# A change to a kernel

A Trainium2 kernel in raw Bass. Each change is traced through the code before it is run; then its result is given, and at the end why.

## The inputs

From the reference program:

~~~python
D_MODEL = 1024
BATCH = 1
SEQ = 256
DEPTH = 4
N_MIXERS = 3
EPS = 1e-6
N_NORMS = 6
D_FF = 2816
CONV_W = 3
ATT_HEADS = 16
ATT_HD = 64
DILATION_PAIRS = ((128, 1), (512, 4), (2048, 16))
N_GROUPS = len(DILATION_PAIRS)
ATT_BLOCK = 128
ROPE_THETA = 500000.0
ROT_DIM = ATT_HD // 4
ML_HEADS = 4
ML_DQK = 128
ML_DV = D_MODEL // ML_HEADS
ML_CHUNK = 64
ML_PROJ = 2 * ML_HEADS * ML_DQK + 2 * ML_HEADS * ML_DV + 2 * ML_HEADS
N_CONV_LAYERS = (DEPTH + 2) // 3
N_ATTN_LAYERS = (DEPTH + 1) // 3
N_MLSTM_LAYERS = DEPTH // 3
kernel_name = "hybrid_conv_dilattn_mlstm_macaron"
_drawn_inputs = setup_inputs
def setup_inputs(seed: int = 0) -> dict:
    key = jax.random.key(seed)
    ks = jax.random.split(key, 18)
    D = D_MODEL
    def w(k, shape, fan_in):
        return jax.random.normal(k, shape, jnp.float32) * fan_in ** -0.5
    return {
        "x": jax.random.normal(ks[0], (BATCH, SEQ, D), jnp.float32),
        "norm_g": 1.0 + 0.05 * jax.random.normal(ks[1], (DEPTH, N_NORMS, D), jnp.float32),
        "ffn1_wg": w(ks[2], (DEPTH, D, D_FF), D),
        "ffn1_wu": w(ks[3], (DEPTH, D, D_FF), D),
        "ffn1_wd": w(ks[4], (DEPTH, D_FF, D), D_FF),
        "ffn2_wg": w(ks[5], (DEPTH, D, D_FF), D),
        "ffn2_wu": w(ks[6], (DEPTH, D, D_FF), D),
        "ffn2_wd": w(ks[7], (DEPTH, D_FF, D), D_FF),
        "conv_w_in": w(ks[8], (N_CONV_LAYERS, D, 3 * D), D),
        "conv_k": w(ks[9], (N_CONV_LAYERS, CONV_W, D), CONV_W),
        "conv_w_out": w(ks[10], (N_CONV_LAYERS, D, D), D),
        "attn_w_in": w(ks[11], (N_ATTN_LAYERS, D, N_GROUPS * 3 * ATT_HEADS * ATT_HD), D),
        "attn_w_out": w(ks[12], (N_ATTN_LAYERS, ATT_HEADS * ATT_HD, D), ATT_HEADS * ATT_HD),
        "mlstm_w_in": w(ks[13], (N_MLSTM_LAYERS, D, ML_PROJ), D),
        "mlstm_b_i": 0.01 * jax.random.normal(ks[14], (N_MLSTM_LAYERS, ML_HEADS), jnp.float32),
        "mlstm_b_f": jnp.linspace(3.0, 6.0, ML_HEADS, dtype=jnp.float32)[None, :]
                     + 0.01 * jax.random.normal(ks[15], (N_MLSTM_LAYERS, ML_HEADS), jnp.float32),
        "mlstm_w_out": w(ks[16], (N_MLSTM_LAYERS, ML_HEADS * ML_DV, D), ML_HEADS * ML_DV),
    }
def setup_inputs(seed=0):
    import zlib
    import numpy as np
    out = dict(_drawn_inputs(seed))
    spreads = {}
    factors = {'mlstm_b_i': 56.402}
    for name, (base, spread) in spreads.items():
        noise = np.random.default_rng([zlib.crc32(name.encode()), seed]).standard_normal(out[name].shape)
        drawn = base * np.exp(spread * noise) if base else spread * noise
        out[name] = __import__('jax').numpy.asarray(drawn.astype(out[name].dtype))
    for name, factor in factors.items():
        out[name] = (out[name] * factor).astype(out[name].dtype)
    return out
~~~

## The kernel

This version passes the check below. Parts that the changes do not touch are left out, as marked.

~~~python
from contextlib import ExitStack
import concourse.bass as bass
from concourse import mybir
F32 = mybir.dt.float32
F32R = mybir.dt.float32r
ALU = mybir.AluOpType
ACT = mybir.ActivationFunctionType
P = 128
D = 1024
SEQ = 256
TILES = SEQ // P
DEPTH = 4
D_FF = 2816
EPS = 1e-6
KD = D // P
CHUNK = 256
CHUNKS = D_FF // CHUNK
FT = CHUNK // P
PIECE = 2048
RAW = 3
RING = 6
CONV_W = 3
CONV_STEPS = D // 256
GROUPS = ((128, 1), (512, 4), (2048, 16))
NG = len(GROUPS)
HD = 64
ROT = HD // 4
# ... lines 28 to 30 left out
NH = 4
# ... lines 32 to 36 left out
FFN_PIECES = 3 * CHUNKS
OUT_PIECES = 4
CONV_PIECES = 3 * CONV_STEPS + OUT_PIECES
ATT_PIECES = QUARTERS * QP + OUT_PIECES
ML_PIECES = 12 + OUT_PIECES
LAYER_KINDS = ("conv", "att", "ml", "conv")
KINDS = [k for mixer in LAYER_KINDS for k in ("ffn", mixer, "ffn")]
COUNT = {"ffn": FFN_PIECES, "conv": CONV_PIECES, "att": ATT_PIECES, "ml": ML_PIECES}
BASE = [sum(COUNT[k] for k in KINDS[:n]) for n in range(len(KINDS) + 1)]
PIECES = BASE[-1]
SUBLAYERS = len(KINDS)
# ... lines 48 to 53 stand in the diff
        def sb(name, shape, dt=F32):
            return ctx.enter_context(nc.sbuf_tensor(name, shape, dt))
        def sem(name):
            return ctx.enter_context(nc.semaphore(name))
        ps = ctx.enter_context(nc.psum_tensor("ps", [P, 8, 512], F32))
        raw = sb("raw", [P, RAW, PIECE])
        w_high = sb("w_high", [P, RING, PIECE], F32R)
        w_low = sb("w_low", [P, RING, PIECE], F32R)
        x = sb("x", [P, TILES, D])
        xn = sb("xn", [P, TILES, D])
        gain = sb("gain", [P, 2, D])
# ... lines 65 to 70 left out
        xT_high = sb("xT_high", [P, KD, SEQ], F32R)
        xT_low = sb("xT_low", [P, KD, SEQ], F32R)
        ident = sb("ident", [P, P])
# ... lines 74 to 89 left out
        conv_kT = sb("conv_kT", [P, 2, CONV_W, KD])
# ... lines 91 to 99 left out
        oT_hi = sb("oT_hi", [P, KD, SEQ], F32R)
        oT_lo = sb("oT_lo", [P, KD, SEQ], F32R)
        silu = from_region([TILES, CHUNK])
        h = from_region([TILES, CHUNK])
        hT_hi = sb("hT_hi", [P, TILES, CHUNK], F32R)
        hT_lo = sb("hT_lo", [P, TILES, CHUNK], F32R)
        loaded = sem("loaded")
        raw_landed = [sem(f"raw_landed{n}") for n in range(RAW)]
        piece_high = sem("piece_high")
        piece_split = sem("piece_split")
        piece_used = sem("piece_used")
        y_ready = sem("y_ready")
        y_mean = sem("y_mean")
# ... lines 113 to 121 left out
        xT_split = sem("xT_split")
        gain_landed = sem("gain_landed")
        consts_set = sem("consts_set")
        gu_ready = sem("gu_ready")
        silu_done = sem("silu_done")
        h_ready = sem("h_ready")
        hT_in_psum = sem("hT_in_psum")
        hT_high_done = sem("hT_high_done")
        hT_split = sem("hT_split")
        oT_high_done = sem("oT_high_done")
        oT_split = sem("oT_split")
        c_copied = sem("c_copied")
        pads_zeroed = sem("pads_zeroed")
        cu_ready = sem("cu_ready")
        tap_done = sem("tap_done")
        conv_ready = sem("conv_ready")
# ... lines 138 to 177 left out
        CONSTS = 16 * 10
        used[0] = 0
        c_sb = from_region([2, SEQ])
        cu = from_region([2, SEQ + 2])
# ... lines 182 to 222 left out
        def w_of(sub):
            return BASE[sub]
        def ffn_no(sub):
            return KINDS[:sub].count("ffn")
        def conv_no(sub):
            return KINDS[:sub].count("conv")
# ... lines 229 to 236 stand in the diff
                base[:, (n % 2) * 384 + P:(n % 2) * 384 + 3 * P]
        block = ctx.enter_context(nc.Block())
        @block.sync
        def _(sp):
            for t in range(TILES):
                sp.dma_start(x[:, t, :], x_in[t * P:(t + 1) * P, :]).then_inc(loaded, 16)
            for n in range(RAW):
                sp.dma_start(raw[:, n, :], stream[n]).then_inc(raw_landed[n], 16)
            with sp.Fori(1, PIECES // RAW) as turn:
                for n in range(RAW):
                    sp.wait_ge(piece_split, RAW * turn + n - RAW + 1)
                    sp.dma_start(raw[:, n, :], stream[RAW * turn + n]).then_inc(raw_landed[n], 16)
# ... lines 249 to 256 left out
        def _(pe):
            def products(acc, lh, ll, rh, rl, start, stop):
                nc.tensor.matmul(acc, lh, rh, start=start, stop=False)
                nc.tensor.matmul(acc, lh, rl, start=False, stop=False)
                return nc.tensor.matmul(acc, ll, rh, start=False, stop=stop)
            def weights_ready(p):
                pe.wait_ge(piece_split, p + 1)
            def transpose_x(joint, t):
                pe.wait_ge(xn_ready, TILES * joint + t + 1)
                if joint == 0 and t == 0:
                    pe.wait_ge(loaded, CONSTS)
                for b in range(2):
                    if t == 1:
# ... lines 270 to 313 stand in the diff
                        last.then_inc(piece_used, 1)
# ... lines 315 to 341 stand in the diff
                for t in range(TILES):
                    tok = slice(t * P, (t + 1) * P)
# ... lines 344 to 364 stand in the diff
                for k in range(KD):
                    tok, cols = slice(t * P, (t + 1) * P), slice(k * 256, (k + 1) * 256)
                    last = products(acc, xT_high[:, k, tok], xT_low[:, k, tok], w_high[:, slot, cols],
                                    w_low[:, slot, cols], k == 0, k == KD - 1)
                return last
# ... lines 370 to 383 stand in the diff
                for t in range(TILES):
                    transpose_x(sub, t)
                    x_ready(sub, t)
# ... lines 387 to 406 left out
                def attend(quarter, qs):
# ... lines 408 to 424 left out
                    def times_v(hh):
                        pe.wait_ge(pT_done, QH * quarter + hh + 1)
                        cols = slice(hh * HD, (hh + 1) * HD)
                        rows = slice(hh % 2 * HD, hh % 2 * HD + HD)
                        bank = 6 + hh // 2
# ... lines 430 to 541 left out
        def _(act):
# ... lines 543 to 551 left out
            def high(p, turn=0):
                if p >= PIECES:
                    return
                act.wait_ge(raw_landed[p % RAW], 16 * (p // RAW + 1) + 32 * turn)
                if p >= RING:
                    act.wait_ge(piece_used, p - RING + 1 + RING * turn)
                nc.scalar.activation(w_high[:, p % RING, :], raw[:, p % RAW, :], ACT.Copy).then_inc(piece_high, 1)
            def square_y(joint, t):
                if t == 0:
                    act.wait_ge(y_ready, joint)
                else:
                    act.wait_ge(piece_used, BASE[joint])
                y = ps[:, Y_BANK + 2 * t:Y_BANK + 2 * t + 2, :].rearrange("p a b -> p (a b)")
                nc.scalar.activation(xn[:, t, :], y, ACT.Square, scale=1.0 / 32,
                                     accum_out=mean_y[:, t:t + 1]).then_inc(y_mean, 1)
            def square_x(joint, t):
                if joint:
                    act.wait_ge(x_updated, TILES * (joint - 1) + t + 1)
                else:
                    act.wait_ge(loaded, CONSTS)
                nc.scalar.activation(xn[:, t, :], x[:, t, :], ACT.Square, scale=1.0 / 32,
                                     accum_out=mean_x[:, t:t + 1]).then_inc(x_mean, 1)
            def xT(joint, t):
# ... lines 575 to 646 stand in the diff
                    def copy_out(i, t):
                        p = w0 + QP * qs + i
                        if t == 0:
                            act.wait_ge(proj_ready, QP * quarter + i + 1)
                        else:
                            act.wait_ge(piece_used, p + 1 + 3 * RING * turn)
                        to = v[:, i // 3, t, :] if i % 3 == 2 else qk[:, i % 2, t, :]
                        nc.scalar.activation(to, ps[:, (2 * i + t) % 4, 0:256], ACT.Copy).then_inc(proj_copied, 1)
                    def copy_qkT(i, t):
                        act.wait_ge(qkT_in_psum, 4 * NG * quarter + 2 * (i // 3 * 2 + i % 3) + t + 1)
                        to = (kT if i % 3 else qT)[:, i // 3, :, t * P:(t + 1) * P]
                        nc.scalar.activation(to, ps[:, 4 + t, 0:2 * P].rearrange("p (j c) -> p j c", j=2),
                                             ACT.Copy).then_inc(qkT_done, 1)
# ... lines 660 to 690 left out
            def mlstm(sub):
# ... lines 692 to 730 left out
                for n in range(NH):
# ... lines 732 to 734 left out
                    high(w0 + 4 + n + 5)
                    if n:
                        copy_aT(n - 1)
                for n in range(NH):
# ... lines 739 to 741 left out
                    high(w0 + 8 + n + 5)
                    if n:
# ... lines 744 to 760 stand in the diff
            nc.vector.memset(ones[:, :], 1.0).then_inc(consts_set, 1)
            def low(p, turn=0):
                if p >= PIECES:
                    return
                dve.wait_ge(piece_high, p + 1 + RING * turn)
                nc.vector.tensor_tensor(w_low[:, p % RING, :], raw[:, p % RAW, :], w_high[:, p % RING, :],
                                        ALU.subtract).then_inc(piece_split, 1)
            def update_x(joint, t):
                n = TILES * (joint - 1) + t + 1
                dve.wait_ge(y_rstd, n)
                dve.wait_ge(gain_landed, 16 * min(1 + 2 * joint, 2 * SUBLAYERS))
                y = ps[:, Y_BANK + 2 * t:Y_BANK + 2 * t + 2, :].rearrange("p a b -> p (a b)")
                nc.vector.scalar_tensor_tensor(out=xn[:, t, :], in0=y, scalar=rstd_y[:, t:t + 1], in1=gain[:, 0, :],
                                               op0=ALU.mult, op1=ALU.mult).then_inc(y_scaled, 1)
                dve.wait_ge(y_scaled, n)
                scale = 0.5 if KINDS[joint - 1] == "ffn" else 1.0
                nc.vector.scalar_tensor_tensor(out=x[:, t, :], in0=xn[:, t, :], scalar=scale, in1=x[:, t, :],
                                               op0=ALU.mult, op1=ALU.add).then_inc(x_updated, 1)
            def pre_norm(joint, t):
                dve.wait_ge(x_rstd, TILES * joint + t + 1)
                if joint == 0:
                    dve.wait_ge(gain_landed, 16)
                nc.vector.scalar_tensor_tensor(out=xn[:, t, :], in0=x[:, t, :], scalar=rstd_x[:, t:t + 1],
                                               in1=gain[:, 1, :], op0=ALU.mult, op1=ALU.mult).then_inc(xn_ready, 1)
            def xT(joint, t):
                for b in range(2):
# ... lines 787 to 877 stand in the diff
                    n = 2 * (i // 3 * 2 + i % 3) + t
                    dve.wait_ge(proj_copied, 2 * QP * quarter + 2 * i + t + 1)
# ... lines 880 to 884 left out
                    nc.vector.tensor_tensor(by_cos, q[:, :, 0:ROT], cos, ALU.mult)
                    nc.vector.tensor_tensor(by_sin, q[:, :, 0:ROT], sin, ALU.mult).then_inc(rope_products, 1)
                    dve.wait_ge(rope_products, 4 * NG * quarter + n + 1)
                    half = ROT // 2
# ... lines 889 to 914 left out
                def o_low(quarter, j):
                    dve.wait_ge(oT_high_done, o0 + 2 * quarter + j + 1)
                    at = bass.ds(2 * quarter + j, 1)
# ... lines 918 to 929 left out
            def mlstm(sub):
                w0, o0 = w_of(sub), ot_before(sub)
# ... lines 932 to 934 left out
                for t in range(TILES):
                    step = nc.vector.tensor_tensor(gates[:, t, :], ps[:, 6, t * 2 * NH:(t + 1) * 2 * NH],
# ... lines 937 to 1005 left out
                def o_low(n):
                    dve.wait_ge(oT_high_done, o0 + n + 1)
                    nc.vector.tensor_tensor(oT_lo[:, 2 * n:2 * n + 2, :].rearrange("p a b -> p (a b)"),
                                            ps[:, 4 + n % 2, :], oT_hi[:, 2 * n:2 * n + 2, :].rearrange("p a b -> p (a b)"),
                                            ALU.subtract).then_inc(oT_split, 1)
                for n in range(NH):
                    a_of(n)
                    low(w0 + 9 + n)
                for n in range(NH):
                    gated_h(n)
                    low(w0 + 13 + n)
                    if n:
# ... lines 1018 to 1033 stand in the diff
            steps = [0]
            def rstd(to, mean, n, arrived, value, done):
                pool.wait_ge(arrived, value)
                nc.gpsimd.tensor_scalar(mean_eps[:, n:n + 1], mean, EPS, None, ALU.add).then_inc(eps_added, 1)
                steps[0] += 1
                pool.wait_ge(eps_added, steps[0])
                nc.gpsimd.tensor_tensor(to, mean_eps[:, n:n + 1], minus_half[:, :], ALU.pow).then_inc(done, 1)
            def of_y(joint, t):
                rstd(rstd_y[:, t:t + 1], mean_y[:, t:t + 1], t, y_mean, TILES * (joint - 1) + t + 1, y_rstd)
# ... lines 1043 to 1054 stand in the diff
    stream = np.empty((PIECES, P, PIECE), np.float32)
    def columns(m, c, n):
# ... lines 1057 to 1063 stand in the diff
        done[kind] += 1
        if kind == "ffn":
# ... lines 1066 to 1077 stand in the diff
                    stream[p + 3 * s + part] = columns(w["conv_w_in"][n], third * D + 256 * s, 256).reshape(P, PIECE)
            put_out(p + 3 * CONV_STEPS, w["conv_w_out"][n])
        elif kind == "att":
            for quarter in range(QUARTERS):
                for i in range(QP):
                    stream[p + QP * quarter + i] = columns(w["attn_w_in"][n], i * D + 256 * quarter, 256).reshape(P, PIECE)
# ... lines 1084 to 1118 left out
~~~

## The check

Each version is built for the chip and then run in the instruction-level simulator with its race detector on. The run must end, and the outputs must be finite and agree with the reference within bounds. A version can fail by a data race, a semaphore race, a deadlock, NaN or inf, wrong values, a read of memory that it has not written, or a refusal by the build. The simulator fills memory that was never written with NaN and refuses most reads of bytes that still belong to an earlier tile.

## Change 1, to the kernel above

~~~diff
--- before.py
+++ after.py
@@ -48,6 +48,10 @@
 GU_BANK = 0
 T_BANK = 2
 Y_BANK = 4
+def gate_up_piece(c):
+    return {0: 0, 1: 2, 2: 6, CHUNKS - 1: 3 * CHUNKS - 3}.get(c, 3 * c - 1)
+def down_piece(c):
+    return {0: 4, 1: 5, CHUNKS - 2: 3 * CHUNKS - 4, CHUNKS - 1: 3 * CHUNKS - 1}.get(c, 3 * c + 4)
 def build(nc, x_in, gains, stream, gate_w, gate_b, conv_k, ident_in, rope_in, att_mask_in, ml_mask_in,
           tri_in, out):
     with ExitStack() as ctx:
@@ -229,8 +233,15 @@
         OT = {"ffn": 0, "conv": CONV_STEPS, "att": 2 * QUARTERS, "ml": NH}
         def ot_before(sub):
             return sum(OT[k] for k in KINDS[:sub])
-        def interleaved(joint):
-            return joint == 0 or KINDS[joint - 1] == "ffn"
+        HALF_STEPS = 2 * CHUNKS
+        def half_step(n):
+            return {1: (1, 0), 2: (0, 1)}.get(n, (n // 2, n % 2))
+        def after_ffn(joint):
+            return joint > 0 and KINDS[joint - 1] == "ffn"
+        def before_ffn(joint):
+            return joint < SUBLAYERS and KINDS[joint] == "ffn"
+        def xT_bank(joint, t, b):
+            return (Y_BANK if t and before_ffn(joint) else T_BANK) + b
         def masked_row(n, t):
             base = xn[:, n // 2, :]
             return base[:, (n % 2) * 384:(n % 2) * 384 + P] if t == 0 else \
@@ -270,44 +281,47 @@
                         pe.wait_ge(xT_split, 4 * joint + b + 1)
                     for k in range(4):
                         f = (4 * b + k) * P
-                        last = nc.tensor.transpose(ps[:, T_BANK + b, k * P:(k + 1) * P], xn[:, t, f:f + P], ident[:, :])
+                        last = nc.tensor.transpose(ps[:, xT_bank(joint, t, b), k * P:(k + 1) * P], xn[:, t, f:f + P], ident[:, :])
                     last.then_inc(xT_in_psum, 1)
-            def x_ready(joint, t):
-                pe.wait_ge(xT_split, 4 * joint + 2 * t + 2)
+            def x_ready(joint, t, half=1):
+                pe.wait_ge(xT_split, 4 * joint + 2 * t + half + 1)
             def ffn(sub):
-                f, w0 = ffn_no(sub), w_of(sub)
-                def gate_up(c, cs, t, turn):
-                    first = 3 * cs - 1 if cs else 0
-                    for half in range(2):
-                        p = w0 + first + half
+                h0, w0 = HALF_STEPS * ffn_no(sub), w_of(sub)
+                def gate_up(cs, t, buf, turn, halves=(0, 1), first_x=False, meanwhile=None):
+                    for half in halves:
+                        p = w0 + gate_up_piece(cs) + half
                         slot = p % RING
                         weights_ready(p + RING * turn)
+                        if first_x:
+                            x_ready(sub, t, half)
                         for k4 in range(4):
                             k = 4 * half + k4
                             tok = slice(t * P, (t + 1) * P)
                             cols = slice(k4 * 512, (k4 + 1) * 512)
-                            last = products(ps[:, GU_BANK + t, :], xT_high[:, k, tok], xT_low[:, k, tok],
+                            last = products(ps[:, GU_BANK + buf, :], xT_high[:, k, tok], xT_low[:, k, tok],
                                             w_high[:, slot, cols], w_low[:, slot, cols], k == 0, k == KD - 1)
+                            if meanwhile and k == meanwhile[0]:
+                                meanwhile[1]()
                         if t == 1:
                             last.then_inc(piece_used, 1)
                     if t == 0:
                         last.then_inc(gu_ready, 1)
-                def transpose_h(c, t):
-                    pe.wait_ge(h_ready, 2 * CHUNKS * f + 2 * c + t + 1)
+                def transpose_h(n, buf):
+                    pe.wait_ge(h_ready, h0 + n + 1)
                     for j in range(FT):
-                        last = nc.tensor.transpose(ps[:, T_BANK + t, j * P:(j + 1) * P], h[:, t, j * P:(j + 1) * P],
+                        last = nc.tensor.transpose(ps[:, T_BANK + buf, j * P:(j + 1) * P], h[:, buf, j * P:(j + 1) * P],
                                                    ident[:, :])
                     last.then_inc(hT_in_psum, 1)
-                def down(c, cs, t, turn):
-                    p = w0 + 3 * (cs + 1) + 1 if cs < CHUNKS - 1 else w0 + FFN_PIECES - 1
+                def down(n, cs, t, buf, turn):
+                    p = w0 + down_piece(cs)
                     slot = p % RING
                     weights_ready(p + RING * turn)
-                    pe.wait_ge(hT_split, 2 * CHUNKS * f + 2 * c + t + 1)
+                    pe.wait_ge(hT_split, h0 + n + 1)
                     for half in range(2):
                         for j in range(FT):
                             cols = slice(j * D + half * 512, j * D + half * 512 + 512)
-                            last = products(ps[:, Y_BANK + 2 * t + half, :], hT_hi[:, t, j * P:(j + 1) * P],
-                                            hT_lo[:, t, j * P:(j + 1) * P], w_high[:, slot, cols],
+                            last = products(ps[:, Y_BANK + 2 * t + half, :], hT_hi[:, buf, j * P:(j + 1) * P],
+                                            hT_lo[:, buf, j * P:(j + 1) * P], w_high[:, slot, cols],
                                             w_low[:, slot, cols], cs == 0 and j == 0,
                                             cs == CHUNKS - 1 and j == FT - 1)
                     if t == 1:
@@ -315,27 +329,52 @@
                     elif cs == CHUNKS - 1:
                         last.then_inc(y_ready, 1)
                 def chunk(c, cs, turn):
-                    gate_up(c, cs, 0, turn)
-                    transpose_h(c - 1, 1)
-                    down(c - 1, cs - 1, 0, turn)
-                    gate_up(c, cs, 1, turn)
-                    transpose_h(c, 0)
-                    down(c - 1, cs - 1, 1, turn)
+                    gate_up(cs, 0, 0, turn)
+                    transpose_h(2 * c - 1, 1)
+                    down(2 * c - 2, cs - 1, 0, 0, turn)
+                    gate_up(cs, 1, 1, turn)
+                    transpose_h(2 * c, 0)
+                    down(2 * c - 1, cs - 1, 1, 1, turn)
+                def first(n, step):
+                    c, t = half_step(n)
+                    if step == "down":
+                        down(n, c, t, n % 2, 0)
+                    elif step == "turn":
+                        transpose_h(n, n % 2)
+                    else:
+                        gate_up(c, t, n % 2, 0, first_x=n in (0, 2),
+                                meanwhile=(5, lambda: transpose_x(sub, 1)) if n == 1 else None)
                 transpose_x(sub, 0)
-                x_ready(sub, 0)
-                gate_up(0, 0, 0, 0)
-                transpose_x(sub, 1)
-                x_ready(sub, 1)
-                gate_up(0, 0, 1, 0)
-                transpose_h(0, 0)
-                chunk(1, 1, 0)
-                with pe.Fori(0, (CHUNKS - 3) // 2) as turn:
-                    chunk(2 * turn + 2, 2, turn)
+                first(0, "gate_up")
+                first(1, "gate_up")
+                first(0, "turn")
+                first(2, "gate_up")
+                first(1, "turn")
+                first(0, "down")
+                first(3, "gate_up")
+                first(2, "turn")
+                first(1, "down")
+                first(4, "gate_up")
+                first(3, "turn")
+                first(2, "down")
+                first(3, "down")
+                first(5, "gate_up")
+                first(4, "turn")
+                with pe.Fori(0, (CHUNKS - 5) // 2) as turn:
                     chunk(2 * turn + 3, 3, turn)
-                chunk(CHUNKS - 1, CHUNKS - 1, 0)
-                transpose_h(CHUNKS - 1, 1)
-                down(CHUNKS - 1, CHUNKS - 1, 0, 0)
-                down(CHUNKS - 1, CHUNKS - 1, 1, 0)
+                    chunk(2 * turn + 4, 4, turn)
+                chunk(CHUNKS - 2, CHUNKS - 2, 0)
+                end = CHUNKS - 1
+                gate_up(end, 0, 0, 0)
+                transpose_h(2 * end - 1, 1)
+                down(2 * end - 2, end - 1, 0, 0, 0)
+                down(2 * end - 1, end - 1, 1, 1, 0)
+                transpose_h(2 * end, 0)
+                gate_up(end, 1, 1, 0, halves=(0,))
+                down(2 * end, end, 0, 0, 0)
+                gate_up(end, 1, 1, 0, halves=(1,))
+                transpose_h(2 * end + 1, 1)
+                down(2 * end + 1, end, 1, 1, 0)
             def project_out(sub):
                 p0 = w_of(sub + 1) - OUT_PIECES
                 pe.wait_ge(oT_split, ot_before(sub + 1))
@@ -344,21 +383,20 @@
                     for q in range(OUT_PIECES):
                         slot = (p0 + q) % RING
                         weights_ready(p0 + q)
-                        for k in range(KD):
-                            cols = slice(k * 256, (k + 1) * 256)
-                            last = products(ps[:, Y_BANK + 2 * t + q // 2, q % 2 * 256:q % 2 * 256 + 256],
-                                            oT_hi[:, k, tok], oT_lo[:, k, tok], w_high[:, slot, cols],
-                                            w_low[:, slot, cols], k == 0, k == KD - 1)
+                        for k4 in range(4):
+                            k, cols = 4 * (q % 2) + k4, slice(k4 * 512, (k4 + 1) * 512)
+                            last = products(ps[:, Y_BANK + 2 * t + q // 2, :], oT_hi[:, k, tok], oT_lo[:, k, tok],
+                                            w_high[:, slot, cols], w_low[:, slot, cols], k == 0, k == KD - 1)
                         if t == 1:
                             last.then_inc(piece_used, 1)
                     if t == 0:
                         last.then_inc(y_ready, 1)
-            def features_first(slot, bank, turned=False):
+            def features_first(slot, bank, lo=0, hi=SEQ):
                 for j in range(2):
                     for k in range(KD):
                         cols = slice(k * 256 + j * P, k * 256 + (j + 1) * P)
-                        last = products(ps[:, bank, j * SEQ:(j + 1) * SEQ], w_high[:, slot, cols],
-                                        w_low[:, slot, cols], xT_high[:, k, :], xT_low[:, k, :],
+                        last = products(ps[:, bank, j * SEQ + lo:j * SEQ + hi], w_high[:, slot, cols],
+                                        w_low[:, slot, cols], xT_high[:, k, lo:hi], xT_low[:, k, lo:hi],
                                         k == 0, k == KD - 1)
                 return last
             def tokens_first(slot, acc, t):
@@ -370,14 +408,21 @@
             def conv(sub):
                 w0 = w_of(sub)
                 for t in range(TILES):
-                    transpose_x(sub, t)
+                    if t == 0:
+                        transpose_x(sub, 0)
                     x_ready(sub, t)
-                with pe.Fori(0, CONV_STEPS // 2) as turn:
-                    for s in range(2):
-                        for part in range(3):
-                            p = w0 + 3 * s + part
-                            weights_ready(p + RING * turn)
-                            features_first(p % RING, 4 * s + part).then_inc(piece_used, 1)
+                    for part in range(3):
+                        weights_ready(w0 + part)
+                        last = features_first((w0 + part) % RING, 4 + part, t * P, (t + 1) * P)
+                        if t == 1:
+                            last.then_inc(piece_used, 1)
+                    if t == 0:
+                        transpose_x(sub, 1)
+                for s in range(1, CONV_STEPS):
+                    for part in range(3):
+                        p = w0 + 3 * s + part
+                        weights_ready(p)
+                        features_first(p % RING, 4 * ((s + 1) % 2) + part).then_inc(piece_used, 1)
                 project_out(sub)
             def attention(sub):
                 w0 = w_of(sub)
@@ -575,72 +620,100 @@
                 for b in range(2):
                     act.wait_ge(xT_in_psum, 4 * joint + 2 * t + b + 1)
                     nc.scalar.activation(xT_high[:, 4 * b:4 * b + 4, t * P:(t + 1) * P],
-                                         ps[:, T_BANK + b, :].rearrange("p (k c) -> p k c", k=4),
+                                         ps[:, xT_bank(joint, t, b), :].rearrange("p (k c) -> p k c", k=4),
                                          ACT.Copy).then_inc(xT_high_done, 1)
-            def joint_part(joint, between):
-                if interleaved(joint):
-                    if joint:
-                        for t in range(TILES):
-                            square_y(joint, t)
-                    if joint < SUBLAYERS:
-                        for t in range(TILES):
-                            square_x(joint, t)
-                        for t in range(TILES):
-                            xT(joint, t)
+            def silu_of(sub, n, cs, t, buf, turn=0):
+                if t == 0:
+                    act.wait_ge(gu_ready, CHUNKS * ffn_no(sub) + cs + 1 + 2 * turn)
                 else:
-                    for t in range(TILES):
-                        square_y(joint, t)
-                        square_x(joint, t)
-                        xT(joint, t)
-                        if t == 0:
-                            between()
+                    act.wait_ge(piece_used, w_of(sub) + gate_up_piece(cs) + 2 + RING * turn)
+                nc.scalar.activation(silu[:, buf, :], ps[:, GU_BANK + buf, 0:CHUNK], ACT.Silu).then_inc(silu_done, 1)
+            def hT(sub, n, buf):
+                act.wait_ge(hT_in_psum, HALF_STEPS * ffn_no(sub) + n + 1)
+                nc.scalar.activation(hT_hi[:, buf, :], ps[:, T_BANK + buf, 0:CHUNK], ACT.Copy).then_inc(hT_high_done, 1)
+            def joint_part(joint):
+                w0, last = w_of(joint), HALF_STEPS - 1
+                if joint:
+                    square_y(joint, 0)
+                if after_ffn(joint):
+                    silu_of(joint - 1, last, CHUNKS - 1, 1, 1)
+                elif joint:
+                    high(w0 + 2)
                 if joint < SUBLAYERS:
-                    act.dma_start(gain[:, 0, :], gains[2 * joint + 1].partition_broadcast(P)).then_inc(gain_landed, 16)
-                    if joint + 1 < SUBLAYERS:
-                        act.dma_start(gain[:, 1, :], gains[2 * joint + 2].partition_broadcast(P)).then_inc(gain_landed, 16)
+                    square_x(joint, 0)
+                if joint == 0:
+                    square_x(joint, 1)
+                    high(0)
+                elif after_ffn(joint):
+                    hT(joint - 1, last, 1)
+                else:
+                    high(w0 + 3)
+                if joint < SUBLAYERS:
+                    xT(joint, 0)
+                if joint == 0:
+                    for p in range(1, 4):
+                        high(p)
+                elif after_ffn(joint):
+                    high(w0 + 3)
+                if joint:
+                    square_y(joint, 1)
+                if joint == SUBLAYERS:
+                    return
+                if joint:
+                    square_x(joint, 1)
+                if before_ffn(joint):
+                    silu_of(joint, 0, 0, 0, 0)
+                xT(joint, 1)
+                act.dma_start(gain[:, 0, :], gains[2 * joint + 1].partition_broadcast(P)).then_inc(gain_landed, 16)
+                if joint + 1 < SUBLAYERS:
+                    act.dma_start(gain[:, 1, :], gains[2 * joint + 2].partition_broadcast(P)).then_inc(gain_landed, 16)
             def ffn(sub):
-                f, w0 = ffn_no(sub), w_of(sub)
-                def silu_of(c, t):
-                    if t == 0:
-                        act.wait_ge(gu_ready, CHUNKS * f + c + 1)
-                    else:
-                        act.wait_ge(piece_used, w0 + (2 if isinstance(c, int) and c == 0 else 3 * c + 1))
-                    nc.scalar.activation(silu[:, t, :], ps[:, GU_BANK + t, 0:CHUNK], ACT.Silu).then_inc(silu_done, 1)
-                def hT(c, t):
-                    act.wait_ge(hT_in_psum, 2 * CHUNKS * f + 2 * c + t + 1)
-                    nc.scalar.activation(hT_hi[:, t, :], ps[:, T_BANK + t, 0:CHUNK], ACT.Copy).then_inc(hT_high_done, 1)
+                w0 = w_of(sub)
+                def first(n):
+                    silu_of(sub, n, *half_step(n), n % 2)
                 def chunk(c, cs, turn):
                     p = w0 + 3 * cs + 2
-                    silu_of(c - 1, 1)
+                    silu_of(sub, 2 * c - 1, cs - 1, 1, 1, turn)
                     high(p, turn)
-                    hT(c - 1, 1)
+                    hT(sub, 2 * c - 1, 1)
                     high(p + 1, turn)
-                    silu_of(c, 0)
+                    silu_of(sub, 2 * c, cs, 0, 0, turn)
                     high(p + 2, turn)
-                    hT(c, 0)
-                silu_of(0, 0)
-                hT(0, 0)
-                chunk(1, 1, 0)
-                with act.Fori(0, (CHUNKS - 3) // 2) as turn:
-                    chunk(2 * turn + 2, 2, turn)
+                    hT(sub, 2 * c, 0)
+                hT(sub, 0, 0)
+                first(1)
+                high(w0 + 4)
+                hT(sub, 1, 1)
+                first(2)
+                high(w0 + 5)
+                high(w0 + 6)
+                hT(sub, 2, 0)
+                first(3)
+                high(w0 + 7)
+                high(w0 + 8)
+                hT(sub, 3, 1)
+                first(4)
+                high(w0 + 9)
+                hT(sub, 4, 0)
+                high(w0 + 10)
+                with act.Fori(0, (CHUNKS - 5) // 2) as turn:
                     chunk(2 * turn + 3, 3, turn)
+                    chunk(2 * turn + 4, 4, turn)
+                chunk(CHUNKS - 2, CHUNKS - 2, 0)
                 chunk(CHUNKS - 1, CHUNKS - 1, 0)
-                silu_of(CHUNKS - 1, 1)
                 high(w0 + FFN_PIECES + 2)
-                hT(CHUNKS - 1, 1)
-                high(w0 + FFN_PIECES + 3)
             def conv(sub):
                 w0, n0 = w_of(sub), CONV_STEPS * conv_no(sub)
-                with act.Fori(0, CONV_STEPS // 2) as turn:
-                    for s in range(2):
-                        p = w0 + 3 * s
-                        act.wait_ge(piece_used, p + 1 + RING * turn)
-                        nc.scalar.activation(c_sb.rearrange("p a b -> p (a b)"), ps[:, 4 * s, :], ACT.Copy).then_inc(c_copied, 1)
-                        high(p + 5, turn)
-                        high(p + 6, turn)
-                        high(p + 7, turn)
-                        act.wait_ge(conv_ready, n0 + s + 1 + 2 * turn)
-                        nc.scalar.activation(oT_hi[:, bass.ds(4 * turn + 2 * s, 2), :], z, ACT.Copy).then_inc(oT_high_done, 1)
+                for s in range(CONV_STEPS):
+                    p = w0 + 3 * s
+                    act.wait_ge(piece_used, p + 1)
+                    nc.scalar.activation(c_sb.rearrange("p a b -> p (a b)"), ps[:, 4 * ((s + 1) % 2), :],
+                                         ACT.Copy).then_inc(c_copied, 1)
+                    high(p + 5)
+                    high(p + 6)
+                    high(p + 7)
+                    act.wait_ge(conv_ready, n0 + s + 1)
+                    nc.scalar.activation(oT_hi[:, 2 * s:2 * s + 2, :], z, ACT.Copy).then_inc(oT_high_done, 1)
             def attention(sub):
                 w0 = w_of(sub)
                 def project(quarter, qs, turn):
@@ -744,17 +817,14 @@
                         o_high(n - 1)
                 o_high(NH - 1)
             program = {"ffn": ffn, "conv": conv, "att": attention, "ml": mlstm}
-            act.wait_ge(loaded, CONSTS)
-            for p in range(4):
-                high(p)
             for sub, kind in enumerate(KINDS):
-                w0 = w_of(sub)
-                after_ffn = sub == 0 or KINDS[sub - 1] == "ffn"
-                joint_part(sub, lambda: high(w0 + 1))
-                for p in range(4 if after_ffn else 2, 5):
-                    high(w0 + p)
+                joint_part(sub)
+                if kind != "ffn":
+                    high(w_of(sub) + 4)
                 program[kind](sub)
-            joint_part(SUBLAYERS, None)
+                if kind != "ffn":
+                    high(w_of(sub + 1) + 1)
+            joint_part(SUBLAYERS)
         @block.vector
         def _(dve):
             nc.vector.memset(minus_half[:, :], -0.5).then_inc(consts_set, 1)
@@ -787,91 +857,115 @@
                     dve.wait_ge(xT_high_done, 4 * joint + 2 * t + b + 1)
                     cols = slice(t * P, (t + 1) * P)
                     nc.vector.tensor_tensor(xT_low[:, 4 * b:4 * b + 4, cols],
-                                            ps[:, T_BANK + b, :].rearrange("p (k c) -> p k c", k=4),
+                                            ps[:, xT_bank(joint, t, b), :].rearrange("p (k c) -> p k c", k=4),
                                             xT_high[:, 4 * b:4 * b + 4, cols], ALU.subtract).then_inc(xT_split, 1)
-            def joint_part(joint, between):
-                if interleaved(joint):
-                    if joint:
-                        for t in range(TILES):
-                            update_x(joint, t)
-                    if joint < SUBLAYERS:
-                        for t in range(TILES):
-                            pre_norm(joint, t)
-                            xT(joint, t)
-                else:
-                    for t in range(TILES):
-                        update_x(joint, t)
-                        pre_norm(joint, t)
-                        xT(joint, t)
-                        if t == 0:
-                            between()
+            def times_up(sub, n, buf):
+                dve.wait_ge(silu_done, HALF_STEPS * ffn_no(sub) + n + 1)
+                nc.vector.tensor_tensor(h[:, buf, :], silu[:, buf, :], ps[:, GU_BANK + buf, CHUNK:2 * CHUNK],
+                                        ALU.mult).then_inc(h_ready, 1)
+            def hT(sub, n, buf):
+                dve.wait_ge(hT_high_done, HALF_STEPS * ffn_no(sub) + n + 1)
+                nc.vector.tensor_tensor(hT_lo[:, buf, :], ps[:, T_BANK + buf, 0:CHUNK], hT_hi[:, buf, :],
+                                        ALU.subtract).then_inc(hT_split, 1)
+            def joint_part(joint):
+                w0, last = w_of(joint), HALF_STEPS - 1
+                if joint:
+                    update_x(joint, 0)
+                if after_ffn(joint):
+                    times_up(joint - 1, last, 1)
+                    hT(joint - 1, last, 1)
+                if joint < SUBLAYERS:
+                    pre_norm(joint, 0)
+                    if joint == 0:
+                        low(0)
+                    xT(joint, 0)
+                if joint == 0:
+                    low(1)
+                elif not after_ffn(joint):
+                    low(w0 + 2)
+                if joint:
+                    update_x(joint, 1)
+                if joint == SUBLAYERS:
+                    return
+                if joint == 0:
+                    pre_norm(joint, 1)
+                    low(2)
+                low(w0 + 3)
+                if before_ffn(joint):
+                    times_up(joint, 0, 0)
+                if joint:
+                    pre_norm(joint, 1)
+                xT(joint, 1)
             def ffn(sub):
-                f, w0 = ffn_no(sub), w_of(sub)
-                def times_up(c, t):
-                    dve.wait_ge(silu_done, 2 * CHUNKS * f + 2 * c + t + 1)
-                    nc.vector.tensor_tensor(h[:, t, :], silu[:, t, :], ps[:, GU_BANK + t, CHUNK:2 * CHUNK],
-                                            ALU.mult).then_inc(h_ready, 1)
-                def hT(c, t):
-                    dve.wait_ge(hT_high_done, 2 * CHUNKS * f + 2 * c + t + 1)
-                    nc.vector.tensor_tensor(hT_lo[:, t, :], ps[:, T_BANK + t, 0:CHUNK], hT_hi[:, t, :],
-                                            ALU.subtract).then_inc(hT_split, 1)
+                w0 = w_of(sub)
                 def chunk(c, cs, turn):
                     p = w0 + 3 * cs + 2
-                    times_up(c - 1, 1)
+                    times_up(sub, 2 * c - 1, 1)
                     low(p, turn)
-                    hT(c - 1, 1)
+                    hT(sub, 2 * c - 1, 1)
                     low(p + 1, turn)
-                    times_up(c, 0)
+                    times_up(sub, 2 * c, 0)
                     low(p + 2, turn)
-                    hT(c, 0)
-                times_up(0, 0)
-                hT(0, 0)
-                chunk(1, 1, 0)
-                with dve.Fori(0, (CHUNKS - 3) // 2) as turn:
-                    chunk(2 * turn + 2, 2, turn)
+                    hT(sub, 2 * c, 0)
+                hT(sub, 0, 0)
+                times_up(sub, 1, 1)
+                low(w0 + 4)
+                hT(sub, 1, 1)
+                times_up(sub, 2, 0)
+                low(w0 + 5)
+                low(w0 + 6)
+                hT(sub, 2, 0)
+                times_up(sub, 3, 1)
+                low(w0 + 7)
+                low(w0 + 8)
+                hT(sub, 3, 1)
+                times_up(sub, 4, 0)
+                low(w0 + 9)
+                hT(sub, 4, 0)
+                low(w0 + 10)
+                with dve.Fori(0, (CHUNKS - 5) // 2) as turn:
                     chunk(2 * turn + 3, 3, turn)
+                    chunk(2 * turn + 4, 4, turn)
+                chunk(CHUNKS - 2, CHUNKS - 2, 0)
                 chunk(CHUNKS - 1, CHUNKS - 1, 0)
-                times_up(CHUNKS - 1, 1)
                 low(w0 + FFN_PIECES + 2)
-                hT(CHUNKS - 1, 1)
-                low(w0 + FFN_PIECES + 3)
             def conv(sub):
                 w0, layer = w_of(sub), conv_no(sub)
                 n0, o0 = CONV_STEPS * layer, ot_before(sub)
                 nc.vector.memset(cu[:, :, 0:2], 0.0).then_inc(pads_zeroed, 1)
                 dve.wait_ge(pads_zeroed, layer + 1)
-                with dve.Fori(0, CONV_STEPS // 2) as turn:
-                    for s in range(2):
-                        p, n = w0 + 3 * s, n0 + s + 2 * turn
-                        low(p + 5, turn)
-                        dve.wait_ge(c_copied, n + 1)
-                        dve.wait_ge(piece_used, p + 2 + RING * turn)
-                        nc.vector.tensor_tensor(cu[:, :, 2:SEQ + 2], c_sb,
-                                                ps[:, 4 * s + 1, :].rearrange("p (j c) -> p j c", j=2),
-                                                ALU.mult).then_inc(cu_ready, 1)
-                        dve.wait_ge(cu_ready, n + 1)
-                        taps = 2 * CONV_W * n
-                        for j in range(CONV_W):
-                            for e in range(2):
-                                k = conv_kT[:, layer, j, bass.ds(4 * turn + 2 * s + e, 1)]
-                                shifted = cu[:, e, CONV_W - 1 - j:CONV_W - 1 - j + SEQ]
-                                if j == 0:
-                                    tap = nc.vector.tensor_scalar(z[:, e, :], shifted, k, None, ALU.mult)
-                                else:
-                                    dve.wait_ge(tap_done, taps + 2 * (j - 1) + e + 1)
-                                    tap = nc.vector.scalar_tensor_tensor(out=z[:, e, :], in0=shifted, scalar=k,
-                                                                         in1=z[:, e, :], op0=ALU.mult, op1=ALU.add)
-                                tap.then_inc(tap_done, 1)
-                        low(p + 6, turn)
-                        dve.wait_ge(piece_used, p + 3 + RING * turn)
-                        dve.wait_ge(tap_done, taps + 2 * CONV_W)
-                        nc.vector.tensor_tensor(z, z, ps[:, 4 * s + 2, :].rearrange("p (j c) -> p j c", j=2),
-                                                ALU.mult).then_inc(conv_ready, 1)
-                        low(p + 7, turn)
-                        dve.wait_ge(oT_high_done, o0 + s + 1 + 2 * turn)
-                        block_at = bass.ds(4 * turn + 2 * s, 2)
-                        nc.vector.tensor_tensor(oT_lo[:, block_at, :], z, oT_hi[:, block_at, :],
-                                                ALU.subtract).then_inc(oT_split, 1)
+                for s in range(CONV_STEPS):
+                    p, n, bank = w0 + 3 * s, n0 + s, 4 * ((s + 1) % 2)
+                    low(p + 5)
+                    dve.wait_ge(c_copied, n + 1)
+                    dve.wait_ge(piece_used, p + 2)
+                    nc.vector.tensor_tensor(cu[:, :, 2:SEQ + 2], c_sb,
+                                            ps[:, bank + 1, :].rearrange("p (j c) -> p j c", j=2),
+                                            ALU.mult).then_inc(cu_ready, 1)
+                    dve.wait_ge(cu_ready, n + 1)
+                    taps = 2 * CONV_W * n
+                    for j in range(CONV_W):
+                        for e in range(2):
+                            k = conv_kT[:, layer, j, 2 * s + e:2 * s + e + 1]
+                            shifted = cu[:, e, CONV_W - 1 - j:CONV_W - 1 - j + SEQ]
+                            if j == 0:
+                                tap = nc.vector.tensor_scalar(z[:, e, :], shifted, k, None, ALU.mult)
+                            else:
+                                dve.wait_ge(tap_done, taps + 2 * (j - 1) + e + 1)
+                                tap = nc.vector.scalar_tensor_tensor(out=z[:, e, :], in0=shifted, scalar=k,
+                                                                     in1=z[:, e, :], op0=ALU.mult, op1=ALU.add)
+                            tap.then_inc(tap_done, 1)
+                    low(p + 6)
+                    dve.wait_ge(piece_used, p + 3)
+                    dve.wait_ge(tap_done, taps + 2 * CONV_W)
+                    nc.vector.tensor_tensor(z, z, ps[:, bank + 2, :].rearrange("p (j c) -> p j c", j=2),
+                                            ALU.mult).then_inc(conv_ready, 1)
+                    if s + 1 < CONV_STEPS:
+                        low(p + 7)
+                    dve.wait_ge(oT_high_done, o0 + s + 1)
+                    nc.vector.tensor_tensor(oT_lo[:, 2 * s:2 * s + 2, :], z, oT_hi[:, 2 * s:2 * s + 2, :],
+                                            ALU.subtract).then_inc(oT_split, 1)
+                low(p + 7)
             def attention(sub):
                 w0, o0 = w_of(sub), ot_before(sub)
                 def rotate(quarter, i, t):
@@ -1018,16 +1112,14 @@
                         o_low(n - 1)
                 o_low(NH - 1)
             program = {"ffn": ffn, "conv": conv, "att": attention, "ml": mlstm}
-            for p in range(4):
-                low(p)
             for sub, kind in enumerate(KINDS):
-                w0 = w_of(sub)
-                after_ffn = sub == 0 or KINDS[sub - 1] == "ffn"
-                joint_part(sub, lambda: low(w0 + 1))
-                for p in range(4 if after_ffn else 2, 5):
-                    low(w0 + p)
+                joint_part(sub)
+                if kind != "ffn":
+                    low(w_of(sub) + 4)
                 program[kind](sub)
-            joint_part(SUBLAYERS, None)
+                if kind != "ffn":
+                    low(w_of(sub + 1) + 1)
+            joint_part(SUBLAYERS)
         @block.gpsimd
         def _(pool):
             pool.wait_ge(consts_set, 1)
@@ -1043,12 +1135,11 @@
             def of_x(joint, t):
                 rstd(rstd_x[:, t:t + 1], mean_x[:, t:t + 1], TILES + t, x_mean, TILES * joint + t + 1, x_rstd)
             for joint in range(SUBLAYERS + 1):
-                order = [(of_y, 0), (of_y, 1), (of_x, 0), (of_x, 1)] if interleaved(joint) else \
-                    [(of_y, 0), (of_x, 0), (of_y, 1), (of_x, 1)]
-                for of, t in order:
-                    if of is of_y and joint == 0 or of is of_x and joint == SUBLAYERS:
-                        continue
-                    of(joint, t)
+                for t in range(TILES):
+                    if joint:
+                        of_y(joint, t)
+                    if joint < SUBLAYERS:
+                        of_x(joint, t)
 def lay_out(inputs):
     import numpy as np
     w = {k: np.asarray(v) for k, v in inputs.items()}
@@ -1057,7 +1148,7 @@
         return m[:, c:c + n].reshape(KD, P, n).transpose(1, 0, 2)
     def put_out(p, m):
         for q in range(OUT_PIECES):
-            stream[p + q] = columns(m, 256 * q, 256).reshape(P, PIECE)
+            stream[p + q] = columns(m, 512 * (q // 2), 512)[:, 4 * (q % 2):4 * (q % 2) + 4].reshape(P, PIECE)
     done = {"ffn": 0, "conv": 0, "att": 0, "ml": 0}
     for sub, kind in enumerate(KINDS):
         p, n = BASE[sub], done[kind]
@@ -1066,12 +1157,11 @@
             name = "ffn1" if sub % 3 == 0 else "ffn2"
             wg, wu, wd = (w[f"{name}_{s}"][sub // 3] for s in ("wg", "wu", "wd"))
             for c in range(CHUNKS):
-                at = p + (3 * c - 1 if c else 0)
+                at = p + gate_up_piece(c)
                 both = np.stack([columns(wg, c * CHUNK, CHUNK), columns(wu, c * CHUNK, CHUNK)], axis=2)
                 for half in range(2):
                     stream[at + half] = both[:, 4 * half:4 * half + 4].reshape(P, PIECE)
-                at = p + (3 * (c + 1) + 1 if c < CHUNKS - 1 else FFN_PIECES - 1)
-                stream[at] = wd[c * CHUNK:(c + 1) * CHUNK].reshape(FT, P, D).transpose(1, 0, 2).reshape(P, PIECE)
+                stream[p + down_piece(c)] = wd[c * CHUNK:(c + 1) * CHUNK].reshape(FT, P, D).transpose(1, 0, 2).reshape(P, PIECE)
         elif kind == "conv":
             for s in range(CONV_STEPS):
                 for part, third in enumerate((1, 2, 0)):
~~~

### Trace

1. The hunks in order:
   - New piece maps `gate_up_piece` and `down_piece`.
   - Helpers `half_step` and `xT_bank`; the latter moves tile 1's transposes to banks 4,5 before an ffn.
   - PE `transpose_x`, `x_ready` and the ffn order: GU banks 0,1, T banks 2,3, Y banks 4 to 7; `piece_used`, `gu_ready`, `h_ready`, `hT_split`.
   - `project_out` pieces become 512 columns wide.
   - PE `conv` is unrolled, with step 0 split by token tile.
   - ACT and DVE `joint_part`, ffn and conv are reordered, and their drivers change.
   - Pool takes one order for all joints.
   - `lay_out` follows the new maps.

2. Do the maps cover 0..32 once? Gate/up pairs start at 0, 2, 6, 8, 11, 14, 17, 20, 23, 26, 30. Down pieces are 4, 5, 10, 13, 16, 19, 22, 25, 28, 29, 32. Every number appears once, and `lay_out` uses the same functions.

3. Does PE release pieces in number order?
   - The prologue releases 0,1 (n=2), 2,3 (n=3), 4, 5 (downs 2 and 3), then 6,7 (n=5).
   - The loop has (11-5)//2 = 3 trips. Trip 0 releases 8,9,10 and 11,12,13; trip 2 ends at 25. `chunk(9)` releases 26,27,28.
   - The tail releases 29, 30, 31, 32.
   - Adding `RING * turn` to pieces 8, 10, 11, 13 gives 14, 16, 17, 19, which match chunks 5 and 6. The order holds.

4. ACT's wait in the loop is `gate_up_piece(cs) + 2 + RING * turn` with cs-1 = 2 on trip 0, which is 8: right. On trip 1 it is 14, while chunk 4's pair is released at 13. Can the extra count hang? Count 14 is `down(7, ...)` in chunk 4. It needs `hT_split` for n=7, which ACT and DVE finish in chunk 4, and the preceding `transpose_h(8)` needs `times_up(8)`, also in chunk 4. ACT only waits longer than needed. With cs-1 = 3 the wait is 10, then 16, both exact.

5. GU and h buffers. Gate_up n=2 follows `first(0, "turn")`, which waits `h_ready` 1. n=3 follows turn 1, n=4 follows turn 2, n=5 follows turn 3, n=6 follows turn 4. In the tail n=21 follows `transpose_h(19)`. Each waits for `times_up(n-2)`, so bank and h reuse are ordered.

6. Highs and lows. The ffn prologue does 4 to 10, chunk 3 does 11,12,13, and chunk 10 does 32,33,34 before 35. `joint_part` then does the next `w0 + 3`. High 35 needs piece 29 used; `down(19)` releases it before `transpose_h(20)`. No gap or repeat appears, and DVE keeps the same order.

7. Does the ffn-to-joint junction stop? `y_ready` comes from `down(20)`, so ACT's `square_y(joint, 0)` and DVE's `update_x(joint, 0)` can run. The last silu waits for count w+32, which the second half of the tail gate_up gives. Then the last `times_up`, `transpose_h(21)`, `hT` and `down(21)` follow. For joint 0, ACT's `high(0)` to `high(3)` meet DVE's lows, and PE's n=0 gives `gu_ready` before n=1 needs `xn_ready` 2. No cycle found.

8. Tile 1's x transposes before an ffn use banks 4,5. Old readers of y tile 0 are `square_y(joint, 0)` and `update_x(joint, 0)`; the latter precedes `pre_norm(joint, 1)` on DVE, whose `xn_ready` PE awaits. The new write of banks 4,5 is `down(0)`, after n=2, which with `first_x` waits `xT_split` 4*joint+4. Both sides are closed.

9. Conv step 0. After `transpose_x(sub, 0)` PE does `x_ready(sub, 0)`, a wait for `xT_split` at 4*joint+2. It then runs `features_first(..., 4 + part, t * P, (t + 1) * P)` for parts 0,1,2: banks 4, 5 and 6. Y tile 0 is in banks 4,5 and y tile 1 is `Y_BANK + 2*1`, banks 6,7. Is y tile 1 already consumed when part 2 writes bank 6?
   - DVE `joint_part(1)`: `update_x(1, 0)`, last `times_up` and `hT`, `pre_norm(1, 0)`, `xT(1, 0)`, and only afterwards `update_x(1, 1)`, whose first instruction reads banks 6,7.
   - ACT: `xT(1, 0)`, `high(w0 + 3)`, then `square_y(1, 1)`, also reading banks 6,7.
   - Count 4*joint+2 is reached at `xT(1, 0)`, before both reads.

10. Could another PE wait cover it? `weights_ready(w0 + 2)` needs the split of piece w0+2. DVE made that with `low(w0 + FFN_PIECES + 2)` at the end of the preceding ffn, before this joint. `xn_ready` for tile 0 is also before `update_x(1, 1)`. The covering waits, `transpose_x(sub, 1)` and `x_ready(sub, 1)`, come only after all three parts of t=0. In the other direction, `square_y(1, 1)` waits `piece_used` at BASE[1], and t=0 parts increment nothing. So the part 2 write of bank 6 is unordered with the ACT and DVE reads.

11. In the code before, both `x_ready` calls preceded the first conv product, and step 0 used banks 0 to 2. Both protections are gone. In time, parts 0 and 1 (96 matmuls) may let the reads go first, so values could come out right, but no semaphore says so. The Trainium skill's PSUM page says a TensorE write and a ScalarE or VectorE access to one bank and quadrant are not arbitrated and must be semaphore-guarded. Bank 6 spans all partitions in both uses.

12. Remaining places.
   - Later conv steps alternate 0-2 and 4-6. Step 1 writes banks 0-2 after `x_ready(sub, 1)`. Is step 2's rewrite of banks 4-6 held behind step 0's readers? `weights_ready(w0 + 6)` needs `low(w0 + 6)`, after the step 0 cu product; piece w0+8's split follows the step 0 z product. Bank 6 is closed there, and banks 4,5 by pieces 6,7.
   - `project_out` halves accumulate k 0..7 over two pieces, matching `put_out`.
   - Pool's order matches ACT's squares.

13. Forecast: the first conv, sublayer 1, leaves bank 6 written by PE with nothing ordering it against the reads of y tile 1. The missing order exists on every schedule, and nothing earlier in sublayer 0 was found to fail. A race report is the expected first failure; wrong values would need a slower ACT or DVE.

Verdict before the run: it fails with a data race (chance of passing: 8 in 100).

### Result

The version failed with a data race.

~~~text
PsumBankConflict: PSUM bank conflict (core 0): PE WRITE(ps) and the earlier Activation READ(ps) both use PSUM bank 6, partitions 0-31, and nothing orders them: the earlier instruction is Activation instruction #103 and engine PE is only synchronized with Activation instructions through #101.
Prior Instruction I-9758 : ACT Activation wait:S[piece_used]>=33 out=[dt.float32@xn_set+1024:[[2048, 128], [1, 1024]], dt.float32@mean_y_set+1:[[2, 128], [1, 1]]] in=[dt.float32@ps_set+3072:[[4096, 128], [1, 1024]], 0, 0.03125, 0] func=ActivationFunctionType.Square  update:S[y_mean]++1
Current Instruction I-876 :  PE Matmult wait:S[piece_split]>=36 out=[dt.float32@ps_set+3072:[[4096, 128], [1, 128]]] in=[dt.float32r@xT_high_set:[[2048, 128], [1, 128]], dt.float32r@w_high_set+10240:[[12288, 128], [1, 128]]] start_tensor_calc=True stop_tensor_calc=False tile_size=(128, 128) tile_position=(0, 0) 
~~~

## Trying a fix

Step 9 found this fault. `piece_split>=36` is w0+2+1 with w0=33; offset 3072 is bank 6. PE reaches ACT #101, the second `xT(1, 0)` copy, while #103 is `square_y(1, 1)`. Waiting for `x_updated` at `TILES * sub` orders both reads.

~~~diff
--- before.py
+++ after.py
@@ -414,4 +414,6 @@
                     for part in range(3):
                         weights_ready(w0 + part)
+                        if t == 0 and part == 2:
+                            pe.wait_ge(x_updated, TILES * sub)
                         last = features_first((w0 + part) % RING, 4 + part, t * P, (t + 1) * P)
                         if t == 1:
~~~

For sublayer 1 the count is 2, given by `update_x(1, 1)`, which follows `square_y(1, 1)` through Pool's `y_rstd`. It needs only PE work already issued, so no cycle is seen. Parts 0 and 1 still run before that wait, and the second conv gets it too. The remaining risk is a hidden fault in later sublayers, whose attention and mLSTM lines are partly left out. Chance of passing: 85 in 100.

The patched version passed the check.

The pass confirms that `x_updated` at `TILES * sub` closes the race without a deadlock, in both convs; the patched version was not run on a chip. It cures the fault: the wait is a real order on both readers. It gives up the overlap of part 2 of tile 0 with `update_x(sub, 1)`. It also waits for that function's write of `x`, which the bank does not need. Other printed conv steps need no mend.

## Why change 1 failed

The deciding rule is from the message and the PSUM page of the Trainium skill: accesses of two engines to one bank and quadrant must be semaphore-ordered. Before the change, `x_ready(sub, 1)` stood ahead of every conv product and followed `update_x` of tile 1 through `pre_norm`. The page says the chip raises `PSUM_COLLISION` and readers get wrong data on overlap, so a chip is exposed too.

The trace in hindsight. The forecast was right. Steps 9 and 10 decided it, and they hold. The recounts hold too: 96 matmuls for parts 0 and 1 (2·8·3 = 48 each), the wait at 14 for `down(7)`, and piece 35 needing piece 29. The result confirms the ACT read against the bank 6 write; the DVE read named in step 9 follows from the code but the message does not show it. The patched version keeps the ffn order, the piece maps and the joint order, so in the simulator the doubts closed in steps 2 to 8 stay closed.

To carry over. When a product loop is split by token tile and starts on the first tile's wait, check each PSUM bank it writes for readers of the second tile's old result, and whether the first tile's count is raised before those reads.
